# Early operand slots for the second HGRN2 head group, and two added ordering edges on the tensor engine in the hybrid mixer

A Trainium2 kernel in Tile, reviewed for correctness before it was run.

## The reference

~~~python
import math
import jax
import jax.numpy as jnp
from jax import lax
import numpy as np
D_MODEL = 2048
BATCH = 1
SEQ = 256
DEPTH = 2
MEM_LEN = 256
CHUNK = 64
CONV_K = 4
NORM_EPS = 1e-6
L2_EPS = 1e-6
N_EVEN = (DEPTH + 1) // 2
N_ODD = DEPTH // 2
A_HEADS = 8
A_DK = 128
A_DV = D_MODEL // 2 // A_HEADS
A_QK = A_HEADS * A_DK
A_V = A_HEADS * A_DV
B_HEADS = 8
B_DK = 128
B_DV = D_MODEL // 2 // B_HEADS
B_QK = B_HEADS * B_DK
B_V = B_HEADS * B_DV
HY_SIZES = (A_QK, A_QK, A_V, A_V, B_QK, B_QK, B_V, B_V, B_HEADS, B_HEADS)
HY_PROJ = sum(HY_SIZES)
HY_MIX = A_V + B_V
SSD_DINNER = 2 * D_MODEL
SSD_HEADDIM = 64
SSD_HEADS = SSD_DINNER // SSD_HEADDIM
SSD_GROUPS = 8
SSD_DSTATE = 128
SSD_CONV_DIM = SSD_DINNER + 2 * SSD_GROUPS * SSD_DSTATE
SSD_PROJ = SSD_DINNER + SSD_CONV_DIM + SSD_HEADS
XA_HEADS = 4
XA_HEAD_DIM = 128
XA_DIM = XA_HEADS * XA_HEAD_DIM
D_FF = ((8 * D_MODEL + 3 * 256 - 1) // (3 * 256)) * 256
kernel_name = 'hybrid_hgrn2_gdn_ssd_trunk'
def _split(t, sizes):
    idx = [int(s) for s in np.cumsum(sizes)[:-1]]
    return jnp.split(t, idx, axis=-1)
def rmsnorm(x, w):
    xf = x.astype(jnp.float32)
    y = xf * lax.rsqrt(jnp.mean(xf * xf, axis=-1, keepdims=True) + NORM_EPS)
    return (y * w.astype(jnp.float32)).astype(x.dtype)
def heads(t, n):
    return t.reshape(t.shape[0], t.shape[1], n, -1)
def l2norm(t):
    return t * lax.rsqrt(jnp.sum(t * t, axis=-1, keepdims=True) + L2_EPS)
def gated_head_norm(o, w, gate):
    y = o * lax.rsqrt(jnp.mean(o * o, axis=-1, keepdims=True) + NORM_EPS)
    y = y.reshape(o.shape[0], o.shape[1], -1)
    return y * w.astype(jnp.float32) * jax.nn.silu(gate)
def causal_depthwise_conv(x, w):
    k_len, ch = w.shape
    return lax.conv_general_dilated(
        x, w.astype(x.dtype)[:, None, :], window_strides=(1,), padding=[(k_len - 1, 0)],
        dimension_numbers=('NWC', 'WIO', 'NWC'), feature_group_count=ch)
def _to_chunks(t):
    b, s, h, d = t.shape
    return t.reshape(b, s // CHUNK, CHUNK, h, d).transpose(1, 0, 3, 2, 4)
def _to_chunks_scalar(t):
    b, s, h = t.shape
    return t.reshape(b, s // CHUNK, CHUNK, h).transpose(1, 0, 3, 2)
def _from_chunks(t):
    nc, b, h, c, d = t.shape
    return t.transpose(1, 0, 3, 2, 4).reshape(b, nc * c, h, d)
def hgrn2_chunked(q, k, v, log_f):
    bsz, _, nh, dk = q.shape
    dv = v.shape[-1]
    qc, kc, vc = _to_chunks(q), _to_chunks(k), _to_chunks(v)
    gcum = jnp.cumsum(_to_chunks(log_f), axis=3)
    causal = jnp.tril(jnp.ones((CHUNK, CHUNK), bool))
    def step(state, inp):
        q_, k_, v_, g_ = inp
        diff = g_[:, :, :, None, :] - g_[:, :, None, :, :]
        decay = jnp.exp(jnp.where(causal[:, :, None], diff, -jnp.inf))
        attn = jnp.einsum('bhik,bhjk,bhijk->bhij', q_, k_, decay)
        o = jnp.einsum('bhij,bhjv->bhiv', attn, v_) + \
            jnp.einsum('bhik,bhkv->bhiv', q_ * jnp.exp(g_), state)
        g_last = g_[:, :, -1:, :]
        state = state * jnp.exp(g_last[:, :, 0, :])[..., None] + \
            jnp.einsum('bhjk,bhjv->bhkv', k_ * jnp.exp(g_last - g_), v_)
        return state, o
    s0 = jnp.zeros((bsz, nh, dk, dv), jnp.float32)
    _, o = lax.scan(step, s0, (qc, kc, vc, gcum))
    return _from_chunks(o)
def gated_delta_chunked(q, k, v, beta, g):
    bsz, _, nh, dk = q.shape
    dv = v.shape[-1]
    qc, kc, vc = _to_chunks(q), _to_chunks(k), _to_chunks(v)
    bc = _to_chunks_scalar(beta)
    gam = jnp.cumsum(_to_chunks_scalar(g), axis=-1)
    lower = jnp.tril(jnp.ones((CHUNK, CHUNK), bool))
    strict = jnp.tril(jnp.ones((CHUNK, CHUNK), jnp.float32), -1)
    decay = jnp.exp(jnp.where(lower, gam[..., :, None] - gam[..., None, :], -jnp.inf))
    kb = kc * bc[..., None]
    a_mat = jnp.einsum('zbhik,zbhjk->zbhij', kb, kc) * decay * strict
    eye = jnp.eye(CHUNK, dtype=jnp.float32)
    t_mat = lax.linalg.triangular_solve(eye + a_mat, jnp.broadcast_to(eye, a_mat.shape),
                                        left_side=True, lower=True, unit_diagonal=True)
    w = jnp.einsum('zbhij,zbhjk->zbhik', t_mat, kb * jnp.exp(gam)[..., None])
    u = jnp.einsum('zbhij,zbhjv->zbhiv', t_mat, vc * bc[..., None])
    qk = jnp.einsum('zbhik,zbhjk->zbhij', qc, kc) * decay
    q_dec = qc * jnp.exp(gam)[..., None]
    g_last = gam[..., -1]
    k_dec = kc * jnp.exp(g_last[..., None] - gam)[..., None]
    def step(state, inp):
        w_, u_, qk_, qd_, kd_, gl_ = inp
        v_new = u_ - jnp.einsum('bhck,bhkv->bhcv', w_, state)
        o = jnp.einsum('bhck,bhkv->bhcv', qd_, state) + jnp.einsum('bhij,bhjv->bhiv', qk_, v_new)
        state = state * jnp.exp(gl_)[..., None, None] + jnp.einsum('bhck,bhcv->bhkv', kd_, v_new)
        return state, o
    s0 = jnp.zeros((bsz, nh, dk, dv), jnp.float32)
    _, o = lax.scan(step, s0, (w, u, qk, q_dec, k_dec, g_last))
    return _from_chunks(o)
def ssd_chunked(x, dt, a_neg, b_in, c_in):
    bsz, seq, nh, hp = x.shape
    ng, ns = b_in.shape[2], b_in.shape[3]
    nr = nh // ng
    nc = seq // CHUNK
    xc = (x * dt[..., None]).reshape(bsz, nc, CHUNK, ng, nr, hp).transpose(1, 0, 2, 3, 4, 5)
    ac = (dt * a_neg).reshape(bsz, nc, CHUNK, ng, nr).transpose(1, 0, 3, 4, 2)
    bc = b_in.reshape(bsz, nc, CHUNK, ng, ns).transpose(1, 0, 2, 3, 4)
    cc = c_in.reshape(bsz, nc, CHUNK, ng, ns).transpose(1, 0, 2, 3, 4)
    acum = jnp.cumsum(ac, axis=-1)
    lower = jnp.tril(jnp.ones((CHUNK, CHUNK), bool))
    lmat = jnp.exp(jnp.where(lower, acum[..., :, None] - acum[..., None, :], -jnp.inf))
    cb = jnp.einsum('zbign,zbjgn->zbgij', cc, bc)
    y_diag = jnp.einsum('zbgrij,zbjgrp->zbigrp', cb[:, :, :, None] * lmat, xc)
    decay_states = jnp.exp(acum[..., -1:] - acum).transpose(0, 1, 4, 2, 3)
    chunk_states = jnp.einsum('zbjgn,zbjgrp->zbgrpn', bc, xc * decay_states[..., None])
    chunk_decay = jnp.exp(acum[..., -1])
    def step(h, inp):
        st, dec = inp
        return h * dec[..., None, None] + st, h
    h0 = jnp.zeros((bsz, ng, nr, hp, ns), jnp.float32)
    _, h_prev = lax.scan(step, h0, (chunk_states, chunk_decay))
    y_off = jnp.einsum('zbign,zbgrpn->zbigrp', cc, h_prev) * \
        jnp.exp(acum).transpose(0, 1, 4, 2, 3)[..., None]
    y = (y_diag + y_off).transpose(1, 0, 2, 3, 4, 5)
    return y.reshape(bsz, seq, nh, hp)
def hgrn2_gdn_mixer(u, w_in, lb, hgrn_norm, gdn_conv_w, gdn_a_log, gdn_dt_bias, gdn_norm, w_out):
    proj = jnp.matmul(u, w_in).astype(jnp.float32)
    a_q, a_f, a_i, a_g, b_q, b_k, b_v, b_g, b_beta, b_a = _split(proj, HY_SIZES)
    lb = lb.astype(jnp.float32)
    log_f = jnp.log(lb + (1.0 - lb) * jax.nn.sigmoid(a_f))
    k_a = (1.0 - lb) * jax.nn.sigmoid(-a_f)
    o_a = hgrn2_chunked(heads(jax.nn.silu(a_q), A_HEADS), heads(k_a, A_HEADS),
                        heads(a_i, A_HEADS), heads(log_f, A_HEADS))
    o_a = gated_head_norm(o_a, hgrn_norm, a_g)
    qkv = jax.nn.silu(causal_depthwise_conv(jnp.concatenate([b_q, b_k, b_v], axis=-1), gdn_conv_w))
    q_b, k_b, v_b = _split(qkv, (B_QK, B_QK, B_V))
    q_b = l2norm(heads(q_b, B_HEADS)) * (B_DK ** -0.5)
    k_b = l2norm(heads(k_b, B_HEADS))
    beta = jax.nn.sigmoid(b_beta)
    g = -jnp.exp(gdn_a_log.astype(jnp.float32)) * jax.nn.softplus(b_a + gdn_dt_bias.astype(jnp.float32))
    o_b = gated_delta_chunked(q_b, k_b, heads(v_b, B_HEADS), beta, g)
    o_b = gated_head_norm(o_b, gdn_norm, b_g)
    return jnp.matmul(jnp.concatenate([o_a, o_b], axis=-1), w_out.astype(jnp.float32))
def mamba2_mixer(u, w_in, conv_w, conv_b, dt_bias, a_log, d_skip, norm_w, w_out):
    proj = jnp.matmul(u, w_in).astype(jnp.float32)
    z, xbc, dt_raw = _split(proj, (SSD_DINNER, SSD_CONV_DIM, SSD_HEADS))
    xbc = jax.nn.silu(causal_depthwise_conv(xbc, conv_w) + conv_b.astype(jnp.float32))
    xs, b_in, c_in = _split(xbc, (SSD_DINNER, SSD_GROUPS * SSD_DSTATE, SSD_GROUPS * SSD_DSTATE))
    bsz, seq, _ = u.shape
    dt = jax.nn.softplus(dt_raw + dt_bias.astype(jnp.float32))
    a_neg = -jnp.exp(a_log.astype(jnp.float32))
    xh = xs.reshape(bsz, seq, SSD_HEADS, SSD_HEADDIM)
    y = ssd_chunked(xh, dt, a_neg,
                    b_in.reshape(bsz, seq, SSD_GROUPS, SSD_DSTATE),
                    c_in.reshape(bsz, seq, SSD_GROUPS, SSD_DSTATE))
    y = (y + d_skip.astype(jnp.float32)[:, None] * xh).reshape(bsz, seq, SSD_DINNER)
    y = rmsnorm(y * jax.nn.silu(z), norm_w)
    return jnp.matmul(y, w_out.astype(jnp.float32))
def memory_cross_attention(h, m, wq, wk, wv, wo):
    bsz, seq, _ = h.shape
    q = jnp.matmul(h, wq).reshape(bsz, seq, XA_HEADS, XA_HEAD_DIM)
    k = jnp.matmul(m, wk).reshape(bsz, m.shape[1], XA_HEADS, XA_HEAD_DIM)
    v = jnp.matmul(m, wv).reshape(bsz, m.shape[1], XA_HEADS, XA_HEAD_DIM)
    s = jnp.einsum('bshd,bmhd->bhsm', q.astype(jnp.float32), k.astype(jnp.float32)) * (XA_HEAD_DIM ** -0.5)
    p = jax.nn.softmax(s, axis=-1)
    o = jnp.einsum('bhsm,bmhd->bshd', p, v.astype(jnp.float32)).reshape(bsz, seq, XA_DIM)
    return jnp.matmul(o, wo.astype(jnp.float32))
def swiglu(h, w_gate, w_up, w_down):
    return jnp.matmul(jax.nn.silu(jnp.matmul(h, w_gate)) * jnp.matmul(h, w_up), w_down)
def _normal(key, shape, scale):
    return scale * jax.random.normal(key, shape, jnp.float32)
def _dense(key, shape):
    return _normal(key, shape, shape[-2] ** -0.5)
def _gain(key, shape):
    return 1.0 + _normal(key, shape, 0.02)
def _dt_bias(key, shape):
    dt = jnp.exp(jax.random.uniform(key, shape, jnp.float32, math.log(1e-3), math.log(1e-1)))
    return dt + jnp.log(-jnp.expm1(-dt))
def _a_log(key, shape):
    return jnp.log(jax.random.uniform(key, shape, jnp.float32, 1.0, 16.0))
def setup_inputs(seed: int = 0) -> dict:
    key = jax.random.key(seed)
    ks = jax.random.split(key, 32)
    return {
        'x': _normal(ks[0], (BATCH, SEQ, D_MODEL), 1.0),
        'mem': _normal(ks[1], (BATCH, MEM_LEN, D_MODEL), 1.0),
        'norm_mix': _gain(ks[2], (DEPTH, D_MODEL)),
        'norm_xattn': _gain(ks[3], (DEPTH, D_MODEL)),
        'norm_mem': _gain(ks[4], (DEPTH, D_MODEL)),
        'norm_ffn': _gain(ks[5], (DEPTH, D_MODEL)),
        'norm_final': _gain(ks[6], (D_MODEL,)),
        'hy_w_in': _dense(ks[7], (N_EVEN, D_MODEL, HY_PROJ)),
        'hgrn_lb_logits': _normal(ks[8], (N_EVEN + 1, A_QK), 0.1),
        'hgrn_norm': _gain(ks[9], (N_EVEN, A_V)),
        'gdn_conv_w': _normal(ks[10], (N_EVEN, CONV_K, B_QK + B_QK + B_V), CONV_K ** -0.5),
        'gdn_a_log': _a_log(ks[11], (N_EVEN, B_HEADS)),
        'gdn_dt_bias': _dt_bias(ks[12], (N_EVEN, B_HEADS)),
        'gdn_norm': _gain(ks[13], (N_EVEN, B_V)),
        'hy_w_out': _dense(ks[14], (N_EVEN, HY_MIX, D_MODEL)),
        'ssd_w_in': _dense(ks[15], (N_ODD, D_MODEL, SSD_PROJ)),
        'ssd_conv_w': _normal(ks[16], (N_ODD, CONV_K, SSD_CONV_DIM), CONV_K ** -0.5),
        'ssd_conv_b': _normal(ks[17], (N_ODD, SSD_CONV_DIM), 0.02),
        'ssd_dt_bias': _dt_bias(ks[18], (N_ODD, SSD_HEADS)),
        'ssd_a_log': _a_log(ks[19], (N_ODD, SSD_HEADS)),
        'ssd_d': 1.0 + _normal(ks[20], (N_ODD, SSD_HEADS), 0.1),
        'ssd_norm': _gain(ks[21], (N_ODD, SSD_DINNER)),
        'ssd_w_out': _dense(ks[22], (N_ODD, SSD_DINNER, D_MODEL)),
        'xa_wq': _dense(ks[23], (DEPTH, D_MODEL, XA_DIM)),
        'xa_wk': _dense(ks[24], (DEPTH, D_MODEL, XA_DIM)),
        'xa_wv': _dense(ks[25], (DEPTH, D_MODEL, XA_DIM)),
        'xa_wo': _dense(ks[26], (DEPTH, XA_DIM, D_MODEL)),
        'ffn_w_gate': _dense(ks[27], (DEPTH, D_MODEL, D_FF)),
        'ffn_w_up': _dense(ks[28], (DEPTH, D_MODEL, D_FF)),
        'ffn_w_down': _dense(ks[29], (DEPTH, D_FF, D_MODEL)),
    }
def reference(x, mem, norm_mix, norm_xattn, norm_mem, norm_ffn, norm_final,
              hy_w_in, hgrn_lb_logits, hgrn_norm, gdn_conv_w, gdn_a_log, gdn_dt_bias, gdn_norm, hy_w_out,
              ssd_w_in, ssd_conv_w, ssd_conv_b, ssd_dt_bias, ssd_a_log, ssd_d, ssd_norm, ssd_w_out,
              xa_wq, xa_wk, xa_wv, xa_wo, ffn_w_gate, ffn_w_up, ffn_w_down):
    lower_bounds = jnp.cumsum(jax.nn.softmax(hgrn_lb_logits.astype(jnp.float32), axis=0), axis=0)
    h = x
    for layer in range(DEPTH):
        u = rmsnorm(h, norm_mix[layer])
        if layer % 2 == 0:
            e = layer // 2
            mix = hgrn2_gdn_mixer(u, hy_w_in[e], lower_bounds[e], hgrn_norm[e], gdn_conv_w[e],
                                  gdn_a_log[e], gdn_dt_bias[e], gdn_norm[e], hy_w_out[e])
        else:
            o = layer // 2
            mix = mamba2_mixer(u, ssd_w_in[o], ssd_conv_w[o], ssd_conv_b[o], ssd_dt_bias[o],
                               ssd_a_log[o], ssd_d[o], ssd_norm[o], ssd_w_out[o])
        h = h + mix.astype(h.dtype)
        xa = memory_cross_attention(rmsnorm(h, norm_xattn[layer]), rmsnorm(mem, norm_mem[layer]),
                                    xa_wq[layer], xa_wk[layer], xa_wv[layer], xa_wo[layer])
        h = h + xa.astype(h.dtype)
        ff = swiglu(rmsnorm(h, norm_ffn[layer]), ffn_w_gate[layer], ffn_w_up[layer], ffn_w_down[layer])
        h = h + ff.astype(h.dtype)
    return rmsnorm(h, norm_final)
_drawn_inputs = setup_inputs
def setup_inputs(seed=0):
    import zlib
    import numpy as np
    out = dict(_drawn_inputs(seed))
    spreads = {}
    factors = {'norm_xattn': 8.0,
     'norm_mem': 8.0,
     'norm_ffn': 2.794,
     'norm_final': 2.785,
     'hgrn_lb_logits': 8.0,
     'hgrn_norm': 5.421,
     'gdn_norm': 5.556,
     'ssd_conv_b': 3.218,
     'ssd_norm': 4.342}
    for name, (base, spread) in spreads.items():
        noise = np.random.default_rng([zlib.crc32(name.encode()), seed]).standard_normal(out[name].shape)
        drawn = base * np.exp(spread * noise) if base else spread * noise
        out[name] = jnp.asarray(drawn.astype(out[name].dtype))
    for name, factor in factors.items():
        out[name] = (out[name] * factor).astype(out[name].dtype)
    return out
~~~

## The kernel before

This version passed the check below.

Parts that the change does not touch are left out, as marked.

~~~python
from contextlib import ExitStack
import numpy as np
import concourse.bass as bass
import concourse.tile as tile
from concourse import mybir
from concourse._compat import with_exitstack
F32 = mybir.dt.float32
F32R = mybir.dt.float32r
U32 = mybir.dt.uint32
I32 = mybir.dt.int32
AF = mybir.ActivationFunctionType
ALU = mybir.AluOpType
AX = mybir.AxisListType
PSUM = bass.MemoryType.PSUM
P = 128
D = 2048
T = 256
KT = D // P
DFF = 5632
EPS = 1e-6
COLS = {}
_n = 0
for _name, _w in (("norm_mix", 32), ("norm_xattn", 32), ("norm_mem", 32), ("norm_ffn", 32), ("norm_final", 16),
                  ("lb", 16), ("hgrn_norm", 8), ("gdn_conv", 96), ("gdn_norm", 8),
                  ("ssd_conv", 192), ("ssd_conv_b", 48), ("ssd_norm", 32), ("ssd_d", 32),
                  ("gdn_a_log", 8), ("gdn_dt_bias", 8), ("ssd_a_log", 64), ("ssd_dt_bias", 64)):
    COLS[_name] = (_n, _w)
    _n += _w
NCOLS = _n
C_ID, C_GT, C_LE = 0, 128, 256
C_LV = 384
LEVELS = (1, 2, 4, 8, 16, 32, 64)
BLOCKS = {
# ... lines 34 to 47 left out
FIRST = {}
# ... lines 49 to 53 left out
BUFS = {"b2": 4, "tmp": 2, "sm": 2}
NCST = C_LV + 128 * len(LEVELS)
def constants():
    a = np.arange(P)[:, None]
    b = np.arange(P)[None, :]
    parts = [a == b, a > b, a <= b]
    for s in LEVELS:
        parts.append(((b // s) % 2 == 1) & (a // s == b // s - 1))
    return np.concatenate([p.astype(np.float32) for p in parts], axis=1)
@with_exitstack
def trunk(ctx: ExitStack, tc: tile.TileContext, A: dict, out: bass.AP):
    nc = tc.nc
    pe, act, dve, pool = nc.tensor, nc.scalar, nc.vector, nc.gpsimd
    cp = ctx.enter_context(tc.tile_pool(name="const", bufs=1))
    wp = ctx.enter_context(tc.tile_pool(name="w", bufs=4))
    up = ctx.enter_context(tc.tile_pool(name="u", bufs=16))
    mp = ctx.enter_context(tc.tile_pool(name="m", bufs=1))
    dp = ctx.enter_context(tc.tile_pool(name="d", bufs=1, space=bass.MemoryType.DRAM))
    pa = ctx.enter_context(tc.tile_pool(name="pa", bufs=4, space=PSUM))
    pt = ctx.enter_context(tc.tile_pool(name="pt", bufs=1, space=PSUM))
    pm = ctx.enter_context(tc.tile_pool(name="pm", bufs=3, space=PSUM))
    cols = cp.tile([P, NCOLS], F32, name="cols")
    nc.scalar.dma_start(cols[:, 0:KT], A["cols"][:, 0:KT])
    warm = cp.tile([P, 1], F32, name="warm")
    pool.memset(warm, 1.0)
    act.activation(warm, warm, AF.Square)
    cst = cp.tile([P, C_LV], F32, name="cst")
    ident = cst[:, C_ID:C_ID + P]
    le = cst[:, C_LE:C_LE + P]
    eps = cp.tile([P, 1], F32, name="eps")
    pool.memset(eps, EPS)
    mr = cp.tile([P, 2, P], F32R, name="mr")
    gt_r, ones_r = mr[:, 0, :], mr[:, 1, :]
    gt, ones = gt_r.bitcast(F32), ones_r.bitcast(F32)
    def later(ins):
        return tc.keep_in_program_order(ins)
    def constants_in():
        later(nc.sync.dma_start(cst, A["cst"][:, 0:C_LV]))
        later(nc.sync.dma_start(cols[:, KT:], A["cols"][:, KT:]))
        dve.tensor_copy(gt_r, cst[:, C_GT:C_GT + P])
        dve.tensor_scalar(ones_r, ident, 0.0, 1.0, op0=ALU.mult, op1=ALU.add)
    def col(name, i=0, n=1):
        o = COLS[name][0] + i
        return cols[:, o:o + n]
    def mm(o, lhsT, rhs, start=True, stop=True):
        return pe.matmul(o, lhsT=lhsT, rhs=rhs, start=start, stop=stop, skip_group_check=True)
    def tt(e, o, a, b, op):
        e.tensor_tensor(o, a, b, op=op)
    def stt(o, a, s, b, op0, op1):
        dve.scalar_tensor_tensor(o, a, s, b, op0=op0, op1=op1)
    def t4(tag, shape, dt=F32):
        return mp.tile(shape, dt, name=tag, tag=tag, bufs=BUFS.get(tag, 1))
    def psb(shape=None):
        return pm.tile(shape or [P, 512], F32, name="mx", tag="mx")
    def log_exp_tables():
        tc.keep_in_program_order(act.preload_act_table_set("natural_log_exp_and_others"))
    def rsqrt(o, x, n, eps=EPS):
        shape = list(o.shape)
        tag = "b2" if shape[-1] > 8 else "sm"
        v, w = t4(tag, shape), t4(tag, shape)
        if isinstance(eps, float):
            dve.tensor_scalar(v, x, 1.0 / n, eps, op0=ALU.mult, op1=ALU.add)
        else:
            stt(v, x, 1.0 / n, eps, ALU.mult, ALU.add)
        dve.tensor_scalar(o.bitcast(I32), v.bitcast(I32), -0.5, float(0x5F3759DF), op0=ALU.mult, op1=ALU.add)
        for _ in range(3):
            tt(dve, w, o, o, ALU.mult)
            stt(w, w, -0.5, v, ALU.mult, ALU.mult)
            stt(o, w, 1.5, o, ALU.add, ALU.mult)
    def split(hi, lo, src):
        act.copy(hi, src)
        tt(dve, lo, src, hi.bitcast(F32), ALU.subtract)
    def wtiles(W, k0, nk, n0, n):
        step = 1024 // n
        name, layer = W
        t = FIRST[name, k0, n0, n]
        for kg in range(0, nk, step):
            raw = wp.tile([P, step, n], F32, name="wr", tag="wr", bufs=4)
            nc.sync.dma_start(raw, A[name][layer, t + kg // step].rearrange("p (k n) -> p k n", n=n))
            wh = wp.tile([P, step, n], F32R, name="wh", tag="wh")
            wl = wp.tile([P, step, n], F32R, name="wl", tag="wl")
# ... lines 135 to 137 left out
    def wstat(W, n0, u):
        acc = pa.tile([P, T], F32, name="acc", tag="acc")
# ... lines 140 to 144 left out
        return acc
    stream = []
    def xstat(W, n0, n, u, *rows):
        accs = [pa.tile([P, n], F32, name="acc", tag="acc") for _ in range(2)]
        rows = rows or ((0, KT),)
        nk = sum(r[1] for r in rows)
        tiles = (t[1:] for r in rows for t in wtiles(W, *r, n0, n))
        for k, (wh, wl) in enumerate(tiles):
            for a in range(2):
# ... lines 154 to 156 left out
                mm(accs[a], xh, wl, False, False)
                stream.append(mm(accs[a], xl, wh, False, k == nk - 1))
        return accs
    def utiles():
        return (up.tile([P, 4, T], F32R, name="u", tag="u"), up.tile([P, 4, T], F32R, name="u", tag="u"))
    class Lazy(list):
# ... lines 163 to 165 left out
        def __getitem__(self, i):
            while len(self) <= i:
                self.make(len(self))
            return super().__getitem__(i)
    class SquareSum:
        def __init__(self):
            self.s = cp.tile([P, T], F32, name="ss", tag="ss", bufs=2)
# ... lines 173 to 183 left out
        def column(self, n):
            r = cp.tile([P, 2], F32, name="r", tag="r", bufs=2)
# ... lines 186 to 190 left out
    class Norm:
        def __init__(self, gain, load, r=None):
            self.gain = gain
            self.load = load
            self.u = Lazy(self.block)
            self.ss = None if r else SquareSum()
            self.r = r
        def block(self, nb):
            src = self.load(nb)
            hi, lo = utiles()
            for c in range(4):
                g = col(self.gain[0], self.gain[1] + nb * 4 + c)
                act.activation(hi[:, c], src[:, c], AF.Copy, scale=g)
                stt(lo[:, c], src[:, c], g, hi[:, c].bitcast(F32), ALU.mult, ALU.subtract)
            self.u.append((hi, lo))
            if self.ss:
                self.ss.add(src)
                if nb == 3:
                    self.column()
        def column(self):
            if self.r is None:
                self.r = self.ss.column(D)
            elif callable(self.r):
                self.r = self.r()
            return self.r
    h = [cp.tile([P, 2, 512], F32, name=f"h{nb}") for nb in range(4)]
    def turned(src, i, ps=None):
        if ps is None:
            ps = psb([P, 2, T])
        for x in range(2):
            c = 2 * i + x
            for a in range(2):
                pe.transpose(ps[:, x, a * P:(a + 1) * P], src[a][:, c * P:(c + 1) * P], ident)
        return ps
    class RowNorm:
        def __init__(self, gain):
            self.gain = gain
            self.u = []
            self.ss = cp.tile([P, 2, 4], F32, name="rss", tag="rss", bufs=2)
            self.r = None
        def block(self, nb, src):
            op = utiles()
            hi, lo = op
            for i in range(2):
                ps = turned((src[:, 0], src[:, 1]), i)
                for x in range(2):
                    c = 2 * i + x
                    g = col(self.gain[0], self.gain[1] + nb * 4 + c)
                    act.activation(hi[:, c], ps[:, x], AF.Copy, scale=g)
                    stt(lo[:, c], ps[:, x], g, hi[:, c].bitcast(F32), ALU.mult, ALU.subtract)
            self.u.append(op)
            self.squares(nb, src)
        def squares(self, nb, src):
            for a in range(2):
                act.activation(t4("b2", [P, 512]), src[:, a], AF.Square, accum_out=self.ss[:, a, nb:nb + 1])
        def column(self):
            if self.r is None:
                self.r = cp.tile([P, 2], F32, name="r", tag="r", bufs=2)
# ... lines 249 to 254 left out
    def behind(ins, other):
        tc.add_manual_dep(getattr(ins, "ins", ins), getattr(other, "ins", other).name, mybir.DependencyInfo(
            mybir.DependencyClass.NoSync, mybir.DependencyReason.DATA), reason="order")
    def project(W, u, rows, done=None, parts=None):
        for nb in range(4):
            n = 256 if nb == 3 and (W[0], rows[0][0], nb * 512, 512) not in FIRST else 512
# ... lines 261 to 268 left out
    def softplus(o, x, shape):
# ... lines 270 to 273 left out
        act.activation(e, e, AF.Exp, scale=-1.0)
        dve.tensor_scalar(w, e, 1.0, None, op0=ALU.add)
        dve.tensor_scalar(c, w, -1.0, None, op0=ALU.add)
        tt(dve, c, e, c, ALU.subtract)
        act.activation(w, w, AF.Ln)
# ... lines 279 to 286 left out
    def evict(o, accs, r, func):
        with tc.high_priority():
            for a in range(2):
                act.activation(o[a], accs[a], func, scale=r[:, a:a + 1])
                if func == AF.Sigmoid:
                    stt(o[a], accs[a], r[:, a:a + 1], o[a], ALU.mult, ALU.mult)
    def rows(N, W, n0, func=AF.Copy, first=None):
        accs = xstat(W, n0, 512, N.u)
        if first:
            first()
        r = N.column()
        o = t4("raw", [P, 2, 512])
        o = [o[:, 0], o[:, 1]]
        evict(o, accs, r, func)
        return o
    def columns(N, W, n0, func=AF.Copy, first=None):
        o = rows(N, W, n0, func, first)
        for i in range(2):
            yield i, turned(o, i, pt.tile([P, 2, T], F32, name="tn", tag="tn"))
    def heads_by_token(N, W, n0, c0):
        s = t4("w", [P, T])
        act.copy(s, wstat(W, n0, N.u))
        ps = psb([P, 2, P])
        for a in range(2):
            pe.transpose(ps[:, a], s[:, a * P:(a + 1) * P], ident)
        return ps[:, :, c0:P]
    def decays(gs, h0, pool_e):
        gs, cj = gs
        E = t4(pool_e, [P, 4, 3, P])
        gle = []
        for a in range(2):
            g2 = t4("tmp", [P, 2, 4, P], F32R)
            for q in range(2):
                tt(dve, g2[:, q], gs[q][:, a, h0:h0 + 4].bitcast(F32).unsqueeze(2).to_broadcast([P, 4, P]),
                   le.unsqueeze(1).to_broadcast([P, 4, P]), ALU.mult)
            gle.append(g2)
        p00, p01, p11 = psb([P, 4, P]), psb([P, 4, P]), psb([P, 4, P])
        mm(p00, gt_r, gle[0][:, 0], True, False)
        mm(p00, gt_r, gle[0][:, 1], False, True)
        act.activation(E[:, :, 0, :], p00, AF.Exp)
        mm(p01, ones_r, gle[1][:, 0], True, False)
        mm(p01, ones_r, gle[1][:, 1], False, True)
        for m in range(4):
            act.activation(E[:, m, 1, :], p01[:, m], AF.Exp, bias=cj[:, h0 + m:h0 + m + 1])
        mm(p11, gt_r, gle[1][:, 0], True, False)
        mm(p11, gt_r, gle[1][:, 1], False, True)
        act.activation(E[:, :, 2, :], p11, AF.Exp)
        return E
    def decay_parts(gT, n):
        gh, gl = t4("gh", [P, 2, n], F32R), t4("gl", [P, 2, n], F32R)
        split(gh, gl, gT)
        cj = t4("cj", [P, n])
        ps = psb([P, n])
        mm(ps, gt, gT[:, 0, :])
        dve.tensor_copy(cj, ps)
        return (gh, gl), cj
    def head_norm(o_ps, gate, yT, eps):
        ms = cp.tile([P, 2, 4], F32, name="hms", tag="hms", bufs=1)
        for a in range(2):
            sq = t4("b2", [P, 4, P])
            act.activation(sq, o_ps[a], AF.Square)
            dve.tensor_reduce(ms[:, a], sq, axis=AX.X, op=ALU.add)
        rsqrt(ms, ms, P, eps)
        for a in range(2):
            y = t4("b2", [P, 4, P])
            for m in range(4):
                stt(y[:, m], o_ps[a][:, m], ms[:, a, m:m + 1], gate[:, a, m * P:(m + 1) * P], ALU.mult, ALU.mult)
            for m in range(4):
                pe.transpose(yT[m // 2][:, m % 2, a * P:(a + 1) * P], y[:, m], ident)
    def head_out(yT, norm, g):
        hi, lo = utiles()
        for m in range(4):
            w = col(norm, g * 4 + m)
            ps = yT[m // 2][:, m % 2, :]
            act.activation(hi[:, m, :], ps, AF.Copy, scale=w)
            stt(lo[:, m, :], ps, w, hi[:, m, :].bitcast(F32), ALU.mult, ALU.subtract)
        return hi, lo
    def operand_home():
        o = up.tile([P, 2, 512], F32, name="uf", tag="u")
        pool.memset(o[:, 0, 0:1], 0.0)
        return o
    def gate_rows(N, W, n0, func=AF.Silu, tag="gate", n=512):
        o = t4(tag, [P, 2, 512]) if isinstance(tag, str) else tag
        for c in range(0, 512, n):
            accs = xstat(W, n0 + c, n, N.u)
            evict([o[:, a, c:c + n] for a in range(2)], accs, N.column(), func)
        return o
    def hybrid(N, nxt):
        W = ("hy_w_in", 0)
        lv = t4("big", [P, len(LEVELS) + 1, P])
        mask64 = lv[:, len(LEVELS), :].rearrange("p (a b) -> p a b", a=2)
        pool.memset(mask64, 1.0)
        pool.memset(mask64[:, :, 0:1], 0.0)
        def small_heads():
            ps = heads_by_token(N, W, 8080, 112)
            r = N.column()
            bt, gT = t4("bt", [P, 2, 8]), t4("gT", [P, 2, 8])
            na = cp.tile([P, 8], F32, name="na8")
            act.activation(na, col("gdn_a_log", 0, 8), AF.Exp)
            for a in range(2):
                act.activation(bt[:, a], ps[:, a, 0:8], AF.Sigmoid, scale=r[:, a:a + 1])
                stt(gT[:, a], ps[:, a, 8:16], r[:, a:a + 1], col("gdn_dt_bias", 0, 8), ALU.mult, ALU.add)
            softplus(gT, gT, [P, 2, 8])
            stt(gT, gT, -1.0, na.unsqueeze(1).to_broadcast([P, 2, 8]), ALU.mult, ALU.mult)
            return decay_parts(gT, 8), bt
        def conv_in(j, g, o):
            for i, ps in columns(N, W, 4096 + 1024 * j + 512 * g, first=constants_in if (j, g) == (1, 0) else None):
                for x in range(2):
                    m = 2 * i + x
                    conv(o[:, m, :], ps[:, x], col("gdn_conv", 4 * (8 * j + 4 * g + m), 4))
        d_m, d_x, d_t = [dp.tile([8, P + 1, P], F32, name=f"scratch{i}", tag=f"scratch{i}") for i in range(3)]
        def square(d, a):
            return d[4 * a:4 * a + 4, 0:P, :].rearrange("m j i -> j m i")
        def blocks(d):
            v = d.rearrange("x r c -> x (r c)").rearrange("x (b q) -> x b q", b=8)[:, :, 0:16 * P]
            return v.rearrange("x b (r c) -> x b r c", c=P)[:, :, :, 0:16]
        def levels_in():
            later(nc.sync.dma_start(lv[:, 0:len(LEVELS)], A["cst"][:, C_LV:NCST].rearrange("p (l n) -> p l n", n=P)))
            zero = t4("b2", [P, 4, P])
            pool.memset(zero, 0.0)
            for d in (d_x, d_t):
                for a in range(2):
                    nc.gpsimd.dma_start(square(d, a), zero)
        heads, inverse = [], []
        def gdn(g):
            kq = t4("kq", [P, 4, 2, T])
            nps = psb([P, 2, 2, 4])
            E = None
            for j, dst in ((1, 0), (0, 1)):
# ... lines 416 to 419 left out
                elif not j:
                    E = decays(heads[0], 4 * g, "D")
# ... lines 422 to 431 left out
            nv, rk = t4("nv", [P, 2, 2, 4]), t4("rk", [P, 2, 4])
            dve.tensor_scalar(nv, nps, EPS, None, op0=ALU.add)
            rsqrt(rk, nps[:, 0], 1)
            tt(dve, nv[:, 0], nv[:, 0], rk, ALU.mult)
            tt(dve, rk, rk, rk, ALU.mult)
            tt(dve, rk, rk, heads[1][:, :, 4 * g:4 * g + 4], ALU.mult)
            dve.tensor_scalar(nv[:, 1], nv[:, 1], EPS * P, None, op0=ALU.mult)
            c = t4("cv", [P, 4, T])
            conv_in(2, g, c)
            act.activation(c, c, AF.Silu)
            v = t4("vt", [P, 2, 4, P])
            for a in range(2):
                ps = psb([P, 4, P])
                for m in range(4):
                    pe.transpose(ps[:, m], c[:, m, a * P:(a + 1) * P], ident)
                tt(dve, v[:, a], ps, nv[:, 0, a].unsqueeze(2).to_broadcast([P, 4, P]), ALU.mult)
            gate = gate_rows(N, W, 7168 + 512 * g)
            M = t4("MD", [P, 4, 3, P])
            for m in range(4):
# ... lines 451 to 461 left out
            U = t4("b2", [64, 16, 16])
            nc.gpsimd.dma_start(U, blocks(d_m))
            x = t4("b2", [64, 2, 16, 16])
            w = t4("b2", [64, 16, 16])
            pool.memset(x, 0.0)
            pool.memset(x[:, 0].rearrange("p a b -> p (a b)")[:, ::17], 1.0)
            for k in range(15):
                n, r = 15 - k, k + 1
                o, e = x[:, 0, 0:r, r:16], w[:, 0:r, r:16]
                tt(dve, e, x[:, 0, 0:r, k:r].to_broadcast([64, r, n]),
                   U[:, k:r, r:16].to_broadcast([64, r, n]), ALU.mult)
                tt(dve, o, o, e, ALU.subtract)
            dve.tensor_copy(x[:, 1].rearrange("p a b -> p b a"), x[:, 0])
            X = t4("X", [P, 2, 4, P])
            XT = t4("XT", [P, 2, 4, P])
            for q, (d, t) in enumerate(((d_x, X), (d_t, XT))):
                nc.gpsimd.dma_start(blocks(d), x[:, q])
                for a in range(2):
                    nc.gpsimd.dma_start(t[:, a], square(d, a))
            for li, s in enumerate(LEVELS):
                if s < 16:
                    continue
                mb = lv[:, li, :].unsqueeze(1).to_broadcast([P, 4, P])
                for a in range(2):
                    B = t4("b2", [P, 4, P])
                    tt(dve, B, M[:, :, 2 * a, :], mb, ALU.mult)
                    ps = psb([P, 4, P])
                    for m in range(4):
                        ins = mm(ps[:, m], B[:, m], XT[:, a, m])
                        if (s, a, m) == (16, 0, 0):
                            inverse.append(ins)
                    R = t4("b2", [P, 4, P])
                    act.copy(R, ps)
                    pX = psb([P, 4, P])
                    for m in range(4):
                        mm(pX[:, m], R[:, m], X[:, a, m])
                    if s < 64:
                        pT = psb([P, 4, P])
                        for m in range(4):
                            mm(pT[:, m], X[:, a, m], R[:, m])
                    tt(dve, X[:, a], X[:, a], pX, ALU.subtract)
                    if s < 64:
                        tt(dve, XT[:, a], XT[:, a], pT, ALU.subtract)
            w = t4("w", [P, 2, 4, P])
            ps = psb([P, 4, P])
            for m in range(4):
                mm(ps[:, m], X[:, 0, m], v[:, 0, m])
            act.copy(w[:, 0], ps)
            ps = psb([P, 4, P])
            for m in range(4):
                mm(ps[:, m], M[:, m, 1], w[:, 0, m])
            tt(dve, v[:, 1], v[:, 1], ps, ALU.subtract)
            ps = psb([P, 4, P])
            for m in range(4):
                mm(ps[:, m], X[:, 1, m], v[:, 1, m])
            act.copy(w[:, 1], ps)
            return finish(g, w, gate, lambda m: E[:, m, 0], lambda m: E[:, m, 1], lambda m: E[:, m, 2], "gdn_norm", nv[:, 1])
        def finish(g, v, gate, S00, S01, S11, norm, eps):
            os = [psb([P, 4, P]) for _ in range(2)]
            for m in range(4):
                mm(os[0][:, m], S00(m), v[:, 0, m])
            for m in range(4):
                mm(os[1][:, m], S01(m), v[:, 0, m], True, False)
                mm(os[1][:, m], S11(m), v[:, 1, m], False, True)
            yT = [psb([P, 2, T]) for _ in range(2)]
            head_norm(os, gate, yT, eps)
            return head_out(yT, norm, g)
        def hgrn(g):
            kq = t4("kq", [P, 2, 4, T])
            lf = t4("tmp", [P, 4, T])
            for i, ps in columns(N, W, 1024 + 512 * g):
                act.activation(lf[:, 2 * i:2 * i + 2], ps, AF.Sigmoid)
                act.activation(kq[:, 0, 2 * i:2 * i + 2], ps, AF.Sigmoid, scale=-1.0)
            for m in range(4):
                dve.tensor_scalar(kq[:, 0, m], kq[:, 0, m], lb[:, 1, 4 * g + m:4 * g + m + 1], None, op0=ALU.mult)
            for i, ps in columns(N, W, 512 * g, AF.Sigmoid):
                act.copy(kq[:, 1, 2 * i:2 * i + 2], ps)
            gate = gate_rows(N, W, 3072 + 512 * g, AF.Sigmoid, "gate" if g else homes[0])
            G = t4("cv", [P, 4, T])
            for m in range(4):
                l0, l1 = lb[:, 0, 4 * g + m:4 * g + m + 1], lb[:, 1, 4 * g + m:4 * g + m + 1]
                act.activation(lf[:, m], lf[:, m], AF.Ln, bias=l0, scale=l1)
                for a in range(2):
                    sl = slice(a * P, (a + 1) * P)
                    dve.tensor_tensor_scan(G[:, m, sl], lv[:, len(LEVELS), :], lf[:, m, sl], 0.0,
                                           op0=ALU.mult, op1=ALU.add)
            k, q = kq[:, 0], kq[:, 1]
            S = t4("D", [P, 12, P])
            for i in range(2):
                ps = psb([P, 4, P])
                for x in range(4):
                    m, a = i * 2 + x // 2, x % 2
                    sl = slice(a * P, (a + 1) * P)
                    mm(ps[:, x], k[:, m, sl], q[:, m, sl])
                tt(dve, S[:, 4 * i:4 * i + 4], ps, ident.unsqueeze(1).to_broadcast([P, 4, P]), ALU.mult)
            for li, s in enumerate(LEVELS):
                nb = 1024 // (2 * s)
                vw = lambda t: t.rearrange("p h (b two s) -> p (h b) two s", two=2, s=s)
                Xl = t4("tmp", [P, 4, T])
                Xv, Gv = vw(Xl), vw(G)
                ref = Gv[:, :, 0, s - 1:s].to_broadcast([P, nb, s])
                tt(dve, Xv[:, :, 0, :], ref, Gv[:, :, 0, :], ALU.subtract)
                if s < 64:
                    tt(dve, Xv[:, :, 1, :], Gv[:, :, 1, :], ref, ALU.subtract)
                    act.activation(Xl, Xl, AF.Exp)
                else:
                    act.activation(Xv[:, :, 0, :], Xv[:, :, 0, :], AF.Exp)
                    act.activation(Xv[:, :, 1, :], Gv[:, :, 1, :], AF.Exp)
                tt(dve, Xv[:, :, 0, :], Xv[:, :, 0, :], vw(k)[:, :, 0, :], ALU.mult)
                tt(dve, Xv[:, :, 1, :], Xv[:, :, 1, :], vw(q)[:, :, 1, :], ALU.mult)
                ps = psb([P, 8, 64])
                for x in range(8):
                    m, a = x // 2, x % 2
                    xa = Xl[:, m, a * P:(a + 1) * P]
                    mm(ps[:, x].rearrange("p (b s) -> p b s", s=s), xa,
                       xa.rearrange("p (b two s) -> p b two s", two=2, s=s)[:, :, 1, :])
                right = lambda t: t.rearrange("p x (b two s) -> p x b two s", two=2, s=s)[:, :, :, 1, :]
                msk = right(lv[:, li, :].unsqueeze(1))
                dve.copy_predicated(right(S[:, 0:8]), msk.to_broadcast([P, 8, 64 // s, s]).bitcast(U32),
                                    ps.rearrange("p x (b s) -> p x b s", s=s))
            Xl = t4("tmp", [P, 4, T])
            G4 = G.rearrange("p h (a two s) -> p h a two s", a=2, two=2)
            tt(dve, G4[:, :, :, 1, :], G4[:, :, :, 1, :], G4[:, :, :, 0, 63:64].to_broadcast([P, 4, 2, 64]), ALU.add)
            tt(dve, Xl[:, :, 0:P], G[:, :, P - 1:P].to_broadcast([P, 4, P]), G[:, :, 0:P], ALU.subtract)
            act.activation(Xl[:, :, 0:P], Xl[:, :, 0:P], AF.Exp)
            act.activation(Xl[:, :, P:T], G[:, :, P:T], AF.Exp)
            tt(dve, Xl[:, :, 0:P], Xl[:, :, 0:P], k[:, :, 0:P], ALU.mult)
            tt(dve, Xl[:, :, P:T], Xl[:, :, P:T], q[:, :, P:T], ALU.mult)
            ps = psb([P, 4, P])
            for m in range(4):
                mm(ps[:, m], Xl[:, m, 0:P], Xl[:, m, P:T])
            act.copy(S[:, 8:12], ps)
            v = gate_rows(N, W, 2048 + 512 * g, AF.Copy, "vt" if g else homes[1]).rearrange("p a (m d) -> p a m d", m=4)
            return finish(g, v, gate, lambda m: S[:, 2 * m], lambda m: S[:, 8 + m], lambda m: S[:, 2 * m + 1],
                          "hgrn_norm", EPS)
        yb = [gdn(0)]
        homes = [operand_home(), operand_home()]
        yb.append(gdn(1))
        lg = col("lb", 0, 16)
        mx = cp.tile([P, 8], F32, name="lbm")
        e2 = cp.tile([P, 2, 8], F32, name="lbe")
        lb = cp.tile([P, 2, 8], F32, name="lbs")
        tt(dve, mx, lg[:, 0:8], lg[:, 8:16], ALU.max)
        tt(dve, e2, lg.rearrange("p (r c) -> p r c", r=2), mx.unsqueeze(1).to_broadcast([P, 2, 8]), ALU.subtract)
        act.activation(e2, e2, AF.Exp)
        tt(dve, mx, e2[:, 0], e2[:, 1], ALU.add)
        dve.reciprocal(mx, mx)
        tt(dve, lb[:, 0], e2[:, 0], mx, ALU.mult)
        dve.tensor_scalar(lb[:, 1], lb[:, 0], -1.0, 1.0, op0=ALU.mult, op1=ALU.add)
        Wo = ("hy_w_out", 0)
        ya = [hgrn(0)]
        at = len(stream)
        project(Wo, yb[:1], ((8, 4),))
        behind(inverse[1], stream[at + 15])
        ya.append(hgrn(1))
        project(Wo, yb[1:] + ya[:1], ((12, 4), (0, 4)))
        keys = memory_keys(0)
        project(Wo, ya[1:], ((4, 4),), lambda nb: nxt.block(nb, h[nb]))
        return keys
    mem_r = []
    def memory_keys(layer):
        def load_mem(nb):
            raw = wp.tile([P, 4, T], F32, name="wr", tag="wr", bufs=4)
            nc.sync.dma_start(raw, blk(A["memT"], nb))
            return raw
        M = Norm(("norm_mem", 16 * layer), load_mem, mem_r[0] if mem_r else None)
        k = t4("X", [P, 4, T])
        for i, ps in columns(M, ("xa_wk", layer), 0):
            act.copy(k[:, 2 * i:2 * i + 2], ps)
        if not mem_r:
            mem_r.append(cp.tile([P, 2], F32, name="mem_r"))
            dve.tensor_copy(mem_r[0], M.column())
        return M, k
    def xattn(layer, N, nxt, keys=None):
        q = t4("cv", [P, 4, T])
        for i, ps in columns(N, ("xa_wq", layer), 0):
            act.copy(q[:, 2 * i:2 * i + 2], ps)
        M, k = keys or memory_keys(layer)
        pT = [t4(tg, [P, 4, T]) for tg in ("D", "MD")]
        pr = t4("kq", [P, 2, 4, T])
        sc = float(P) ** -0.5
        sm = cp.tile([P, 2, 4], F32, name="xsm", tag="xsm")
        mx = cp.tile([P, 2, 4], F32, name="xmx", tag="xmx")
        for a in range(2):
            for i in range(2):
                ps = psb([P, 2, T])
                for x in range(2):
                    m = 2 * i + x
                    mm(ps[:, x], q[:, m, a * P:(a + 1) * P], k[:, m])
                mi = mx[:, a, 2 * i:2 * i + 2]
                dve.tensor_reduce(mi, ps, axis=AX.X, op=ALU.max)
                dve.tensor_scalar(mi, mi, -sc, None, op0=ALU.mult)
                for x in range(2):
                    m = 2 * i + x
                    act.activation(pr[:, a, m], ps[:, x], AF.Exp, bias=mx[:, a, m:m + 1], scale=sc,
                                   accum_out=sm[:, a, m:m + 1])
        for a in range(2):
            dve.reciprocal(sm[:, a], sm[:, a])
            tt(dve, pr[:, a], pr[:, a], sm[:, a].unsqueeze(2).to_broadcast([P, 4, T]), ALU.mult)
            for b in range(2):
                ps = psb([P, 4, P])
                for m in range(4):
                    pe.transpose(ps[:, m], pr[:, a, m, b * P:(b + 1) * P], ident)
                (act.copy if b else dve.tensor_copy)(pT[b][:, :, a * P:(a + 1) * P], ps)
        v = gate_rows(M, ("xa_wv", layer), 0, AF.Copy, "XT")
        hi, lo = utiles()
        for i in range(2):
            ps = psb([P, 2, T])
            for x in range(2):
                m = 2 * i + x
                for b in range(2):
                    mm(ps[:, x], v[:, b, m * P:(m + 1) * P], pT[b][:, m], x == 0 and b == 0, b == 1)
            split(hi[:, 2 * i:2 * i + 2], lo[:, 2 * i:2 * i + 2], ps)
        project(("xa_wo", layer), [(hi, lo)], ((0, 4),), lambda nb: nxt.block(nb, h[nb]))
    def ffn(layer, N, done=None, parts=None):
        b0 = 0
        for nblk in (4, 4, 3):
            hid = []
            late = None
            def turn(sg):
                hi, lo = op = utiles()
                for i in range(2):
                    split(hi[:, 2 * i:2 * i + 2], lo[:, 2 * i:2 * i + 2], turned(sg, i))
                hid.append(op)
            for b in range(b0, b0 + nblk):
                ga = xstat(("ffn_w_gate", layer), 512 * b, 512, N.u)
                r = N.column()
                sg = t4(("gate", "raw", "w")[b % 3], [P, 2, 512])
                sg = (sg[:, 0], sg[:, 1])
                for a in range(2):
# ... lines 692 to 699 left out
            last = b0 + nblk == 11
            project(("ffn_w_down", layer), hid, ((4 * b0, 4 * nblk),), done if last else None, parts if last else None)
            b0 += nblk
    def ssd(N, nxt):
        W = ("ssd_w_in", 0)
# ... lines 705 to 718 left out
        def bc(half):
            t = [t4(tag, [P, 4, T]) for tag in ("vt", "gate")]
            for j in range(2):
                for i, ps in columns(N, W, 8192 + 1024 * j + 512 * half):
# ... lines 723 to 727 left out
        def group(g, bct):
# ... lines 729 to 743 left out
            for a in range(2):
                ps = psb([P, 8, 64])
                for m in range(4):
                    pe.transpose(ps[:, 2 * m:2 * m + 2, :].rearrange("p a b -> p (a b)"),
                                 xc[:, m, a * P:(a + 1) * P], ident)
                tt(dve, xd[:, a], ps, dt[:, a, 8 * g:8 * g + 8].unsqueeze(2).to_broadcast([P, 8, 64]), ALU.mult)
            y = t4("X", [P, 4, T])
            for half in range(2):
                E = decays(gs, 8 * g + 4 * half, ("D", "MD")[half])
# ... lines 753 to 762 left out
            for i, z in columns(N, W, 512 * g, AF.Silu):
                tt(dve, y[:, 2 * i:2 * i + 2], y[:, 2 * i:2 * i + 2], z, ALU.mult)
            hi, lo = utiles()
            for m in range(4):
                w = col("ssd_norm", 4 * g + m)
                act.activation(hi[:, m], y[:, m], AF.Copy, scale=w)
                stt(lo[:, m], y[:, m], w, hi[:, m].bitcast(F32), ALU.mult, ALU.subtract)
            ssa.add(y)
            return hi, lo
        Wo = ("ssd_w_out", 0)
        ys = []
        bct = bc(0)
        for g in range(4):
            ys.append(group(g, bct))
        kp = t4("kq", [P, 2, 2, 512])
        part = [t4("XT", [P, 2, 512]), t4("big", [P, 2, 512]), kp[:, 0], kp[:, 1]]
# ... lines 779 to 784 left out
        for g in range(4, 8):
            ys.append(group(g, bct))
        r = ssa.column(2 * D)
        for nb in range(4):
# ... lines 789 to 805 left out
    def input_r():
        load_h()
        N = RowNorm(None)
# ... lines 809 to 826 left out
    fs = cp.tile([P, 2, 4], F32, name="rss", tag="rss", bufs=2)
    fl = t4("sm", [P, 2])
    def final(nb, a, c, n):
# ... lines 830 to 834 left out
        tt(dve, hb, hb, gain[nb // 2][:, nb % 2, c:c + n], ALU.mult)
    ffn(1, N5, None, final)
    r = cp.tile([P, 2], F32, name="r", tag="r", bufs=2)
    dve.tensor_reduce(r, fs, axis=AX.X, op=ALU.add)
    tt(dve, r, r, fl, ALU.add)
    act.activation(r, r, AF.Ln, bias=eps, scale=1.0 / D)
    act.activation(r, r, AF.Exp, scale=-0.5)
    for nb in range(4):
        for a in range(2):
# ... lines 844 to 846 left out
            else:
                dve.tensor_scalar(hb, hb, r[:, a:a + 1], None, op0=ALU.mult)
        nc.sync.dma_start(out[:, nb * 512:(nb + 1) * 512].rearrange("(a p) c -> p a c", p=P), h[nb])
def layout(inputs):
# ... lines 851 to 861 left out
    parts = {
        "norm_mix": c(f["norm_mix"]), "norm_xattn": c(f["norm_xattn"]), "norm_mem": c(f["norm_mem"]),
        "norm_ffn": c(f["norm_ffn"]),
        "norm_final": c(f["norm_final"]), "lb": c(f["hgrn_lb_logits"]), "hgrn_norm": c(f["hgrn_norm"][0]),
        "gdn_conv": cw(f["gdn_conv_w"][0]), "gdn_norm": c(f["gdn_norm"][0]), "ssd_conv": cw(f["ssd_conv_w"][0]),
        "ssd_conv_b": c(f["ssd_conv_b"][0]), "ssd_norm": c(f["ssd_norm"][0]),
# ... lines 868 to 878 left out
def kernel(**inputs):
# ... lines 880 to 883 left out
    A = {n: nc.dram_tensor(f"in_{n}", a.shape, mybir.dt.from_np(a.dtype), kind="ExternalInput").ap()
         for n, a in arrays.items()}
    out = nc.dram_tensor("out", (T, D), F32, kind="ExternalOutput").ap()
# ... lines 887 to 891 left out
~~~

## The change

The change gives the tensor engine projection matmuls to run while it would otherwise wait on serial work. The first triangular inverse of head group 0 is placed behind part of head group 1's second projection. The first output transpose of `hgrn(1)` is placed behind the opening matmuls of the memory-key projection. For the memory operands to be ready that early, `hgrn(1)` claims its two output operand tiles up front with one-column memsets, so its late `head_out` no longer holds up later `u` tiles.

~~~diff
--- before.py
+++ after.py
@@ -339,8 +339,9 @@
         ps = psb([P, n])
         mm(ps, gt, gT[:, 0, :])
         dve.tensor_copy(cj, ps)
         return (gh, gl), cj
+    turns = []
     def head_norm(o_ps, gate, yT, eps):
         ms = cp.tile([P, 2, 4], F32, name="hms", tag="hms", bufs=1)
         for a in range(2):
             sq = t4("b2", [P, 4, P])
@@ -351,11 +352,13 @@
             y = t4("b2", [P, 4, P])
             for m in range(4):
                 stt(y[:, m], o_ps[a][:, m], ms[:, a, m:m + 1], gate[:, a, m * P:(m + 1) * P], ALU.mult, ALU.mult)
             for m in range(4):
-                pe.transpose(yT[m // 2][:, m % 2, a * P:(a + 1) * P], y[:, m], ident)
-    def head_out(yT, norm, g):
-        hi, lo = utiles()
+                ins = pe.transpose(yT[m // 2][:, m % 2, a * P:(a + 1) * P], y[:, m], ident)
+                if (a, m) == (0, 0):
+                    turns.append(ins)
+    def head_out(yT, norm, g, home=None):
+        hi, lo = home or utiles()
         for m in range(4):
             w = col(norm, g * 4 + m)
             ps = yT[m // 2][:, m % 2, :]
             act.activation(hi[:, m, :], ps, AF.Copy, scale=w)
@@ -515,19 +518,24 @@
             for m in range(4):
                 mm(ps[:, m], X[:, 1, m], v[:, 1, m])
             act.copy(w[:, 1], ps)
             return finish(g, w, gate, lambda m: E[:, m, 0], lambda m: E[:, m, 1], lambda m: E[:, m, 2], "gdn_norm", nv[:, 1])
-        def finish(g, v, gate, S00, S01, S11, norm, eps):
+        def finish(g, v, gate, S00, S01, S11, norm, eps, home=None):
             os = [psb([P, 4, P]) for _ in range(2)]
             for m in range(4):
                 mm(os[0][:, m], S00(m), v[:, 0, m])
             for m in range(4):
                 mm(os[1][:, m], S01(m), v[:, 0, m], True, False)
                 mm(os[1][:, m], S11(m), v[:, 1, m], False, True)
             yT = [psb([P, 2, T]) for _ in range(2)]
             head_norm(os, gate, yT, eps)
-            return head_out(yT, norm, g)
+            return head_out(yT, norm, g, home)
         def hgrn(g):
+            home = None
+            if g:
+                home = utiles()
+                for t in home:
+                    pool.memset(t[:, 0, 0:1].bitcast(F32), 0.0)
             kq = t4("kq", [P, 2, 4, T])
             lf = t4("tmp", [P, 4, T])
             for i, ps in columns(N, W, 1024 + 512 * g):
                 act.activation(lf[:, 2 * i:2 * i + 2], ps, AF.Sigmoid)
@@ -592,12 +600,14 @@
                 mm(ps[:, m], Xl[:, m, 0:P], Xl[:, m, P:T])
             act.copy(S[:, 8:12], ps)
             v = gate_rows(N, W, 2048 + 512 * g, AF.Copy, "vt" if g else homes[1]).rearrange("p a (m d) -> p a m d", m=4)
             return finish(g, v, gate, lambda m: S[:, 2 * m], lambda m: S[:, 8 + m], lambda m: S[:, 2 * m + 1],
-                          "hgrn_norm", EPS)
+                          "hgrn_norm", EPS, home)
         yb = [gdn(0)]
         homes = [operand_home(), operand_home()]
+        at = len(stream)
         yb.append(gdn(1))
+        behind(inverse[0], stream[at + 42])
         lg = col("lb", 0, 16)
         mx = cp.tile([P, 8], F32, name="lbm")
         e2 = cp.tile([P, 2, 8], F32, name="lbe")
         lb = cp.tile([P, 2, 8], F32, name="lbs")
@@ -614,9 +624,11 @@
         project(Wo, yb[:1], ((8, 4),))
         behind(inverse[1], stream[at + 15])
         ya.append(hgrn(1))
         project(Wo, yb[1:] + ya[:1], ((12, 4), (0, 4)))
+        at = len(stream)
         keys = memory_keys(0)
+        behind(turns[-1], stream[at + 7])
         project(Wo, ya[1:], ((4, 4),), lambda nb: nxt.block(nb, h[nb]))
         return keys
     mem_r = []
     def memory_keys(layer):
~~~

## The check

The check is the build for the chip, then a run in the instruction-level simulator with its race detector on. The run must end, and the outputs must be finite and agree with the reference within bounds. The ways it can end:

A. it passes
B. a data race: two accesses to the same memory (SBUF, PSUM or DRAM) that nothing orders, a PSUM bank conflict among them
C. a semaphore race: a wait that different increments can meet, or an increment or clear that is not ordered with a wait and can change what the wait sees
D. deadlock or hang: instructions wait on each other for ever, whether the build finds the cycle, the simulator stops, or the run times out
E. NaN or inf turns up in an output or on the way
F. wrong values: finite, but they differ from the reference by more than the check allows
G. a read of memory that was never written or still holds another tile's data, or an access out of bounds
H. the build refuses the kernel: no space, an operand or instruction that the hardware rules do not allow, or a check of the builder such as low-precision accumulation
I. the chip stops the program with an error

## The review, before the run

**Edge 1: `behind(inverse[0], stream[at + 42])`.**
- An `xstat` of width 512 over 16 k-tiles appends 32 entries. `gdn(1)` runs four of them, 128 entries, so index 42 exists: second projection, k=5, a=0.
- `inverse` gets one entry per `gdn` call, so index 0 is group 0.
- The edge deadlocks only if entry 42 needs something after `inverse[0]`. It needs `N.u`, which group 0 already built, weight tiles, and two `acc` slots.
- `acc` has four slots. The group-0 gate takes one pair, group 1's first projection the other, and the second projection reuses the gate's pair.
- So only group 0's gate eviction must have run, and that does not depend on the inverse.
- The `mx` tag is the dangerous one, since group 1's `nps` and `decays` tiles must follow group 0's inverse tiles. Projections write `acc`, and `columns` turns through `pt`, so no `mx` tile lies on the path.
- The `raw`, `cv` and `kq` tags gate only the eviction of group 1's first projection and what follows it. That eviction is not needed by entry 42.

**Edge 2: `behind(turns[-1], stream[at + 7])`.**
- `head_norm` runs four times before this line, so `turns[-1]` belongs to `hgrn(1)`. `at` is retaken just before `memory_keys(0)`.
- Entry 7 is k=3, a=1, so it needs memory block 0 only, plus three `wr` tiles out of four slots.
- Its `acc` slots wait on the preceding `project`, which uses `yb[1]` and `ya[0]`, not `hgrn(1)`'s result. The gate and value evictions of `hgrn(1)` come before its `head_norm`.
- `mx` is not needed before entry 7. The memory norm's `column()` comes after the whole `xstat`.

**The `u` slots (16).**
- `N.u` 8, `yb[0]` 2, `homes` 2, `yb[1]` 2 and `ya[0]` 2 make exactly 16.
- The new home pair and memory block 0 need four more. `yb[0]` is released by the first `project` and `homes` by the end of `hgrn(0)`, which gives four without touching `N.u`.
- Memory blocks 1 to 3 take slots that `N.u` frees after `hgrn(1)`'s last projection.
- First-write order stays `ya[0]`, `ya[1]`, memory blocks. The memset only moves `ya[1]`'s claim earlier, so the later fit against `nxt` is unchanged.

**Data in the home tiles.** The memset touches one column. `head_out` then overwrites `hi[:, m, :]` and `lo[:, m, :]` for all four m, so no unwritten or stale bytes reach `project`. Tile orders the Pool write before the ScalarE and VectorE writes, and orders slot reuse against earlier PE readers.

**PSUM.** `pa` 4 + `pt` 1 + `pm` 3 = 8 banks. The interleaved matmuls write `acc` banks and the inverse and transposes write `mx` banks. The Trainium skill page "PSUM — Partial Sum Buffer" says a starting matmul clears accumulate bits only in its own bank, so the reordering cannot disturb open groups. `yT[1]` still finds a slot among three, since `os[0]` dies after the a=0 products.

**Engine order.** Both edges join PE instructions, so an ordering edge without a semaphore suffices. `behind(inverse[1], stream[at + 15])` already used the same form, with the later-coded instruction placed first.

**Numerics.** No arithmetic changes; only placement and issue order do.

**Least trusted place.** `pool.memset(t[:, 0, 0:1].bitcast(F32), 0.0)` writes plain F32 into an F32R tile that matmuls later read. Elsewhere F32R operands are visibly written by compute instructions with F32R output. A builder check that examines every writer of the tile could object; one that examines the data actually read would see only F32R writes. The earlier `operand_home` was an F32 tile, so it is not an exact precedent. The return value of `pe.transpose` is also newly used, presumably an instruction as for `matmul`.

Chances: A 0.73, B 0.02, C 0.01, D 0.09, E 0.01, F 0.02, G 0.02, H 0.09, I 0.01.

Forecast: A.

## The result

The version passed the check.

## An earlier try

An earlier version of this change deadlocked:

~~~text
DeadlockException: Deadlock detected!
Tile wh_4646 (needed by I-4648, InstTensorCopy from kernel.py::124) is waiting for a slot of tag 'wh' (without tag= or offset=, a tile's tag is its name) of pool 'w' (bufs=4); all of that tag's slots are held by wh_4535, wh_4572, wh_4590, wh_4628.
Tile wr_4682 (needed by I-4683, InstDMACopy from kernel.py::132) is waiting for a slot of tag 'wr' (without tag= or offset=, a tile's tag is its name) of pool 'w' (bufs=4); all of that tag's slots are held by wr_4539, wr_4594, wr_4644, wr_4650.
If the tiles on a line above must be live at the same time, raise bufs= for their tag or give some of them another tag.
  line 894, in kernel: with tile.TileContext(nc, schedule_with_timeline_sim=True) as tc:
~~~

From that version to this one:

~~~diff
--- before.py
+++ after.py
@@ -350,20 +350,20 @@
         rsqrt(ms, ms, P, eps)
         for a in range(2):
             y = t4("b2", [P, 4, P])
             for m in range(4):
                 stt(y[:, m], o_ps[a][:, m], ms[:, a, m:m + 1], gate[:, a, m * P:(m + 1) * P], ALU.mult, ALU.mult)
             for m in range(4):
                 ins = pe.transpose(yT[m // 2][:, m % 2, a * P:(a + 1) * P], y[:, m], ident)
                 if (a, m) == (0, 0):
                     turns.append(ins)
-    def head_out(yT, norm, g):
-        hi, lo = utiles()
+    def head_out(yT, norm, g, home=None):
+        hi, lo = home or utiles()
         for m in range(4):
             w = col(norm, g * 4 + m)
             ps = yT[m // 2][:, m % 2, :]
             act.activation(hi[:, m, :], ps, AF.Copy, scale=w)
             stt(lo[:, m, :], ps, w, hi[:, m, :].bitcast(F32), ALU.mult, ALU.subtract)
         return hi, lo
     def operand_home():
         o = up.tile([P, 2, 512], F32, name="uf", tag="u")
         pool.memset(o[:, 0, 0:1], 0.0)
@@ -513,29 +513,34 @@
             ps = psb([P, 4, P])
             for m in range(4):
                 mm(ps[:, m], M[:, m, 1], w[:, 0, m])
             tt(dve, v[:, 1], v[:, 1], ps, ALU.subtract)
             ps = psb([P, 4, P])
             for m in range(4):
                 mm(ps[:, m], X[:, 1, m], v[:, 1, m])
             act.copy(w[:, 1], ps)
             return finish(g, w, gate, lambda m: E[:, m, 0], lambda m: E[:, m, 1], lambda m: E[:, m, 2], "gdn_norm", nv[:, 1])
-        def finish(g, v, gate, S00, S01, S11, norm, eps):
+        def finish(g, v, gate, S00, S01, S11, norm, eps, home=None):
             os = [psb([P, 4, P]) for _ in range(2)]
             for m in range(4):
                 mm(os[0][:, m], S00(m), v[:, 0, m])
             for m in range(4):
                 mm(os[1][:, m], S01(m), v[:, 0, m], True, False)
                 mm(os[1][:, m], S11(m), v[:, 1, m], False, True)
             yT = [psb([P, 2, T]) for _ in range(2)]
             head_norm(os, gate, yT, eps)
-            return head_out(yT, norm, g)
+            return head_out(yT, norm, g, home)
         def hgrn(g):
+            home = None
+            if g:
+                home = utiles()
+                for t in home:
+                    pool.memset(t[:, 0, 0:1].bitcast(F32), 0.0)
             kq = t4("kq", [P, 2, 4, T])
             lf = t4("tmp", [P, 4, T])
             for i, ps in columns(N, W, 1024 + 512 * g):
                 act.activation(lf[:, 2 * i:2 * i + 2], ps, AF.Sigmoid)
                 act.activation(kq[:, 0, 2 * i:2 * i + 2], ps, AF.Sigmoid, scale=-1.0)
             for m in range(4):
                 dve.tensor_scalar(kq[:, 0, m], kq[:, 0, m], lb[:, 1, 4 * g + m:4 * g + m + 1], None, op0=ALU.mult)
             for i, ps in columns(N, W, 512 * g, AF.Sigmoid):
                 act.copy(kq[:, 1, 2 * i:2 * i + 2], ps)
@@ -590,19 +595,19 @@
             act.activation(Xl[:, :, P:T], G[:, :, P:T], AF.Exp)
             tt(dve, Xl[:, :, 0:P], Xl[:, :, 0:P], k[:, :, 0:P], ALU.mult)
             tt(dve, Xl[:, :, P:T], Xl[:, :, P:T], q[:, :, P:T], ALU.mult)
             ps = psb([P, 4, P])
             for m in range(4):
                 mm(ps[:, m], Xl[:, m, 0:P], Xl[:, m, P:T])
             act.copy(S[:, 8:12], ps)
             v = gate_rows(N, W, 2048 + 512 * g, AF.Copy, "vt" if g else homes[1]).rearrange("p a (m d) -> p a m d", m=4)
             return finish(g, v, gate, lambda m: S[:, 2 * m], lambda m: S[:, 8 + m], lambda m: S[:, 2 * m + 1],
-                          "hgrn_norm", EPS)
+                          "hgrn_norm", EPS, home)
         yb = [gdn(0)]
         homes = [operand_home(), operand_home()]
         at = len(stream)
         yb.append(gdn(1))
         behind(inverse[0], stream[at + 42])
         lg = col("lb", 0, 16)
         mx = cp.tile([P, 8], F32, name="lbm")
         e2 = cp.tile([P, 2, 8], F32, name="lbe")
         lb = cp.tile([P, 2, 8], F32, name="lbs")
~~~

## Why

**What the earlier try decides.** It had the same two edges and the same indices, and it deadlocked. The only difference to this version is where `hgrn(1)`'s operand pair is created and first written. So the two edges do not close a cycle without the late first write, and the early claim is what removes it.

**The cycle, in code order.** The steps in question are:
1. `hgrn(1)`'s first output transpose, `turns[-1]`.
2. `head_out`'s writes to `ya[1]`'s two `u` tiles, which read the transposed `yT`.
3. The memory norm's writes to its block 0 pair, also tag `u`.
4. The memory-key matmul `stream[at + 7]`.

Tiles of one tag are first written in code order, so step 3 waits for step 2. Step 2 needs step 1's result, and step 4 reads step 3's tiles. The edge `behind(turns[-1], stream[at + 7])` makes step 1 wait for step 4, which closes the circle.

**How the message fits.** It names only `wh` and `wr`. Weight tiles for matmuls that cannot run would fill both tags, and `load_mem` draws its raw tile from `wr` too. The message has no line for `u`. That fits a wait for turn rather than a shortage of slots, but the message does not state it.

**Why it holds now.** `home = utiles()` and `pool.memset(t[:, 0, 0:1].bitcast(F32), 0.0)` stand at the head of `hgrn(1)`. The pair's first write now waits for its turn after `ya[0]` and for free slots, not for `turns[-1]`.
- At that point `N.u` (8), `yb[0]` (2), `homes` (2), `yb[1]` (2) and `ya[0]` (2) account for all 16 slots.
- The first `project` releases `yb[0]`'s pair and the end of `hgrn(0)` releases `homes`. That makes four slots, for the home pair and memory block 0.
- Neither release needs `turns[-1]`.

**The index +7.** Each k-tile adds two entries, so entry 7 is k=3, a=1. That is the last entry needing only memory block 0. It takes two weight tiles and one memory tile from the four `wr` slots.

**The index +42.** An `xstat` over 16 k-tiles adds 32 entries, so this is `gdn(1)`'s second projection, k=5, a=0. It needs `N.u`, weights and an `acc` pair. It needs no `mx` tile and none of group 0's inverse. Lines inside `gdn` that set the projection order are left out above; the build accepted the edge.

**Data.** `head_out` takes `home or utiles()` and writes every `m` of `hi` and `lo` in full, so the column of zeros never reaches a matmul. Tile orders the Pool write before the later writes. The build also accepted the F32 memset through a bitcast of an F32R tile.

**Order on the engine.** Both ends of each edge are PE instructions, so a NoSync edge need only fix program order. The arithmetic is unchanged.

**Small slips (not run).**
- Leaving out the memset while keeping `home = utiles()` should bring the cycle back, since `tile()` by itself claims no slot.
- Leaving `head_out` on `utiles()` while the memset stays would also restore it. A second pair would be first written after the transposes and before the memory blocks.
- Not retaking `at` before `memory_keys(0)` would tie the transpose to an older matmul. The edge would then do nothing for the intended overlap.

**Not settled.** No run has only one edge, or other indices. No timing is shown, so whether either edge fills idle time on the tensor engine is open.

## On a chip

The two edges carry no semaphore and rest on program order of the tensor engine; the Trainium skill page "PSUM — Partial Sum Buffer" says that matmuls start and complete in program order, which supports this for a chip. Whether the earlier matmuls shorten the run on a chip is open: nothing shown measures it.

## The review in hindsight

The forecast was right. The step that decided it was the `u` account: sixteen tiles counted, four slots released by `project` and `hgrn(0)`, and "First-write order stays `ya[0]`, `ya[1]`, memory blocks. The memset only moves `ya[1]`'s claim earlier". That is the exact point on which the earlier try and this version differ.

The review stopped short of saying why the claim had to move. It did not state that a pair first written in `head_out` depends on the transpose that the new edge holds back. With that sentence this deadlock path would have been named and ruled out.

One statement is inexact: "The memory norm's `column()` comes after the whole `xstat`". `Norm.block` calls `self.column()` at `nb == 3`, so it comes when block 3 is built, inside the `xstat`. It still comes after entry 7 in the code, so the conclusion stands.

The place named as least trusted, the F32 memset on an F32R tile, was accepted by the build.

## What to carry to other kernels

When an ordering edge makes an earlier-coded instruction wait for a later-coded one, list everything the later one needs, including its turn in each tile tag. If a tile of the same tag is first written between them from the held instruction's result, the build can deadlock even when slots are free. Giving that tile an early first write that depends on nothing held back removed the cycle here. The tags named in a deadlock message may be only those that filled up behind the real wait.
